# A change to a kernel

A Trainium2 kernel in raw Bass. Each change is traced through the code before it is run; then its result is given, and at the end why.

## The inputs

From the reference program:

~~~python
D_MODEL = 1024
BATCH = 1
SEQ = 256
DEPTH = 2
N_META = 16
BLOCK = 128
PAD = BLOCK - N_META
MLA_HEADS = 8
MLA_NOPE = 64
MLA_ROPE = 32
MLA_QK = MLA_NOPE + MLA_ROPE
MLA_V = 64
Q_LORA = 384
KV_LORA = 256
ROPE_BASE = 10000.0
FOX_HEADS = 8
FOX_DIM = 64
CONV_WIDTH = 3
D_FF = 4 * D_MODEL
EPS = 1e-6
NEG = -1e30
N_EVEN = (DEPTH + 1) // 2
N_ODD = DEPTH // 2
ATTN_SPLITS = (Q_LORA, KV_LORA, MLA_ROPE, FOX_HEADS * FOX_DIM, FOX_HEADS * FOX_DIM, FOX_HEADS * FOX_DIM, FOX_HEADS)
ATTN_IN = Q_LORA + KV_LORA + MLA_ROPE + 3 * FOX_HEADS * FOX_DIM + FOX_HEADS
MIX_OUT = MLA_HEADS * MLA_V + FOX_HEADS * FOX_DIM
N_MIXERS = 2
N_ATTN_LAYERS = (DEPTH + 1) // 2
N_MLSTM_LAYERS = DEPTH // 2
DA_HEADS = 8
DA_HEAD_DIM = 64
DA_V_DIM = 2 * DA_HEAD_DIM
DA_PROJ = 3 * DA_HEADS * 2 * DA_HEAD_DIM
Q_BLOCK = 128
REL_BUCKETS = 32
REL_MAX_DIST = 128
ML_HEADS = 4
ML_V_DIM = D_MODEL // ML_HEADS
ML_QK_DIM = ML_V_DIM // 2
ML_CHUNK = 64
CONV_WIDTH_2 = 4
D_FF_2 = 4 * D_MODEL
def setup_inputs(seed=0):
    out = dict(first_inputs(seed))
    for name, value in second_inputs(seed + 1).items():
        if name != "x":
            out[name + "_2"] = value
    return out
def setup_inputs(seed=0):
    import zlib
    import numpy as np
    out = dict(_drawn_inputs(seed))
    spreads = {}
    factors = {'g_mix': 3.331,
     'g_mlp': 3.057,
     'g_cq': 8.0,
     'g_ckv': 8.0,
     'g_q_mla': 8.0,
     'g_k_mla': 8.0,
     'g_q_fox': 8.0,
     'g_k_fox': 8.0,
     'b_forget': 64.0,
     'attn_lambda_q1_2': 200.0,
     'attn_lambda_k1_2': 3.395,
     'attn_lambda_q2_2': 23.208,
     'mlstm_norm_2': 13.216,
     'mlstm_b_i_2': 200.0,
     'mlstm_conv_b_2': 200.0,
     'mlstm_head_norm_2': 128.321,
     'rel_bias_2': 4.664,
     'attn_norm_2': 8.0,
     'attn_lambda_k2_2': 8.0,
     'attn_subln_2': 8.0,
     'mlp_norm_2': 8.0,
     'mlstm_conv_w_2': 4.613}
    for name, (base, spread) in spreads.items():
        noise = np.random.default_rng([zlib.crc32(name.encode()), seed]).standard_normal(out[name].shape)
        drawn = base * np.exp(spread * noise) if base else spread * noise
        out[name] = __import__('jax').numpy.asarray(drawn.astype(out[name].dtype))
    for name, factor in factors.items():
        out[name] = (out[name] * factor).astype(out[name].dtype)
    return out
~~~

## The kernel

This version passes the check below. Parts that the changes do not touch are left out, as marked.

~~~python
from contextlib import ExitStack
import concourse.bass as bass
from concourse import mybir
F32 = mybir.dt.float32
F32R = mybir.dt.float32r
ALU = mybir.AluOpType
ACT = mybir.ActivationFunctionType
P = 128
D = 1024
KB = D // P
N_META, SEQ = 16, 256
T = N_META + SEQ
HALO = N_META - 2
FF = 4 * D
FB = FF // P
EPS = 1e-6
# ... lines 17 to 19 left out
TQ = 96
NT = 3
HEADS = 8
NOPE, ROPE, QK, DV = 64, 32, 96, 64
Q_LORA, KV_LORA = 384, 256
CQB, CKVB = Q_LORA // P, KV_LORA // P
FOX = 64
# ... lines 27 to 29 left out
S = SEQ
TS = S // P
# ... lines 32 to 36 left out
RAW = 4
RING = 4
PSR = 4
MISC = 4
# ... lines 41 to 74 left out
def plan():
    blocks, groups, base = [], 0, {}
    def add(stage, kind, count, per_group):
        nonlocal groups
        base[stage] = (len(blocks), groups)
        for n in range(count):
            blocks.append((kind, groups + n // per_group, n % per_group))
        groups += -(-count // per_group)
# ... lines 83 to 99 left out
    add("up2", "std", FB, 2)
    add("dn2", "std", FB, 2)
    add("m_in", "std", 4, 2)
    add("m_gate", "gate", 1, 1)
# ... lines 104 to 110 stand in the diff
VEC_B = [("attn_norm_2", 8, P), ("attn_subln_2", 1, P), ("mlstm_norm_2", 8, P), ("mlstm_conv_w_2", 32, P),
         ("mlstm_conv_b_2", 8, P), ("mlstm_head_norm_2", 8, P), ("mlp_norm_2", 16, P), ("final_norm_2", 8, P),
         ("mlstm_b_i_2", 1, ML_HEADS), ("mlstm_b_f_2", 1, ML_HEADS)]
def rows_of(vecs):
    at, n = {}, 0
    for name, r, _ in vecs:
        at[name] = n
        n += r
    return at, n
def build(nc, d, out):
    blocks, base = plan()
    n_blocks = len(blocks)
    B = {k: v[0] for k, v in base.items()}
    G = {k: v[1] for k, v in base.items()}
# ... lines 125 to 130 left out
    O, total = {}, 0
    for name, n in counts:
        O[name] = total
        total += n
    row_a, na = rows_of(VEC_A)
    row_b, nb = rows_of(VEC_B)
    FULL, HALOED, LAST = (0, T), (HALO, T - HALO), (N_META, S)
    GAIN = [("a", row_a["g_mix"]), ("a", row_a["g_mlp"]), ("a", row_a["g_mix"] + 8), ("a", row_a["g_mlp"] + 8),
            ("b", row_b["attn_norm_2"]), ("b", row_b["mlp_norm_2"]), ("b", row_b["mlstm_norm_2"]),
            ("b", row_b["mlp_norm_2"] + 8), ("b", row_b["final_norm_2"])]
    MLP = [HALOED, LAST, LAST, LAST]
    UPW = [d["w_mlp_up"][0], d["w_mlp_up"][1], d["mlp_w1_2"][0], d["mlp_w1_2"][1]]
# ... lines 143 to 148 stand in the diff
            return ctx.enter_context(nc.semaphore(name))
        PS = ctx.enter_context(nc.psum_tensor("PS", [P, 8, 512], F32))
        raw = [sb(f"raw{i}", [P, 2 * D]) for i in range(RAW)]
        whi = [sb(f"whi{i}", [P, D], F32R) for i in range(RING)]
        wlo = [sb(f"wlo{i}", [P, D], F32R) for i in range(RING)]
        h = sb("h", [P, KB * T])
        x2, y2 = sb("x2", [P, KB * 2 * T], F32R), sb("y2", [P, KB * 2 * T], F32R)
        xh, xl, yh, yl = (x2, 0), (x2, T), (y2, 0), (y2, T)
        ident, ones = sb("ident", [P, P]), sb("ones", [P, P])
# ... lines 158 to 160 left out
        lnv, rstd, rstd2 = sb("lnv", [P, T]), sb("rstd", [P, T]), sb("rstd2", [P, T])
        sq, acc = sb("sq", [P, 2, T]), sb("acc", [P, T])
        act_r, act_s = sb("act_r", [P, 2, T]), sb("act_s", [P, 2, T])
        tmp = sb("tmp", [P, 2, T])
        lam = sb("lam", [P, 12])
        rel_dram = nc.dram_tensor("rel_dram", (HEADS, 3 * P), F32, kind="Internal").ap()
        rel_many = nc.dram_tensor("rel_many", (P, HEADS * 3 * P), F32, kind="Internal").ap()
# ... lines 168 to 173 stand in the diff
            onehot, rel = sb("onehot", [BUCKETS + 1, 3 * P], F32, s), sb("rel", [BUCKETS + 1, HEADS], F32, s)
            rel_rows = sb("rel_rows", [HEADS, 3 * P], F32, s)
# ... lines 176 to 213 left out
            m_h, m_sq = sb("m_h", [P, 2, 2, S], F32, s), sb("m_sq", [P, 2, S], F32, s)
            m_em, m_d, m_rs = sb("m_em", [P, 2, S], F32, s), sb("m_d", [P, 2, S], F32, s), sb("m_rs", [P, 2, S], F32, s)
# ... lines 216 to 222 stand in the diff
            d_rt d_rtok d_zero d_hi d_lo d_s d_max d_exp d_ratio d_first d_prob d_t d_pt d_o d_osq d_ss d_ln d_rs d_res lam_dot lam_exp lam_done
            ms_done mg_zero m_scaled mq_first mq_conv mq_conv_odd mq_odd_step mq_log mq_arg mq_exp mq_done ms_log ms_arg m_vt m_vtok mg_abs mg_ln mg_rows mg_t mg_u
            m_bc m_arg m_w m_causal m_s m_pr m_nd m_em m_abs m_dmax m_rden m_hn m_hsq m_ss m_ln m_rs m_out""".split()
        Z = {n: sem(n) for n in names}
        w_hi, w_lo, w_used, psum_read = Z["w_hi"], Z["w_lo"], Z["w_used"], Z["psum_read"]
        block = ctx.enter_context(nc.Block())
        def std(ap):
            return ap.rearrange("p (k c) -> p k c", k=KB)
        def raw_view(b):
            kind, g, j = blocks[b]
# ... lines 233 to 235 left out
            if kind == "flog":
                return std(r[:, 0:KB * HEADS])
            if kind == "gate":
                return r[:, 0:KB * 2 * ML_HEADS].rearrange("p (k a c) -> p k a c", k=KB, a=2)
            if kind == "half":
# ... lines 241 to 246 stand in the diff
            r = buf[b % RING]
            if kind == "std":
                return std(r[:, :])
            if kind == "flog":
                return std(r[:, :])[:, :, 0:HEADS]
            if kind == "gate":
# ... lines 253 to 258 stand in the diff
            return view[:, half * n:half * n + n]
        def at(buf, n, tok):
            if isinstance(buf, tuple):
                return buf[0][:, bass.ds(n * (2 * T) + (buf[1] + tok[0]), tok[1])]
            return buf[:, bass.ds(n * T + tok[0], tok[1])]
# ... lines 264 to 281 left out
        def gain(n, k):
            which, col = GAIN[n]
            return (vec_a if which == "a" else vec_b)[:, bass.ds(k + col, 1)]
# ... lines 285 to 290 left out
        def kpn(w):
            return w.rearrange("(k p) n -> p k n", p=P)
# ... lines 293 to 321 left out
        T_BANK, A_O_BANK, SIDE = 5, 6, 7
# ... lines 323 to 348 left out
            return (act_r, act_s)[j // 2 % 2][:, j % 2, 0:S]
        def d_zs(j):
# ... lines 351 to 356 stand in the diff
            return hd, i, t0, rows, t0 + rows
        @block.sync
        def _(sp):
            def load(g, src, i=0, width=2 * P, kbs=KB):
                if g >= RAW:
                    sp.wait_ge(w_lo, i + (last_block[g - RAW] + 1))
                dst = raw[g % RAW][:, 0:kbs * width].rearrange("p (k c) -> p k c", k=kbs)
                sp.dma_start(dst, src).then_inc(raw_ready[g % RAW], 16)
            def linear(stage, w, cols):
                for n, c in enumerate(cols):
                    load(G[stage] + n, kpn(w)[:, :, c:c + 2 * P])
            def mlp(m):
# ... lines 369 to 374 stand in the diff
                        w = kpn(DNW[m][kc * D:(kc + 1) * D, :])
                        load(G[f"dn{m}"] + jj, w[:, :, bass.ds(i * (4 * P) + ng * 2 * P, 2 * P)], i * 16)
            wa = d["w_in_attn"][0]
            sp.dma_start(x_tok[:, :, :], d["x"][0].rearrange("(a p) n -> p a n", p=P)).then_inc(Z["x_in"], 16)
            sp.dma_start(meta_tok[:, :], d["meta_tokens"]).then_inc(Z["x_in"], 16)
            sp.dma_start(vrow_a[:, :], d["v_rows_a"]).then_inc(Z["vec_in"], 16)
            sp.dma_start(vrow_b[:, :], d["v_rows_b"]).then_inc(Z["vec_in"], 16)
# ... lines 382 to 400 left out
            for n, z in enumerate(M_Z[0:M_GATE:2] + M_Z[M_GATE + 1::2]):
                if n == 2:
                    load(G["m_gate"], kpn(wm)[:, :, COL_GATES:COL_GATES + 2 * ML_HEADS], width=2 * ML_HEADS)
                c = z * P + (0 if z < KB else D if z < 2 * KB else -D)
                load(G["m_in"] + n if n < 2 else G["m_rest"] + n - 2, kpn(wm)[:, :, c:c + 2 * P])
            linear("m_out", d["mlstm_w_out_2"][0], range(0, D, 2 * P))
# ... lines 407 to 415 stand in the diff
            def split_hi(b, i=0, per=8):
                if b >= n_blocks:
                    return
                g = blocks[b][1]
                act.wait_ge(raw_ready[g % RAW], i * (16 * (per // 2 // RAW)) + 16 * (g // RAW + 1))
                if b >= RING:
                    act.wait_ge(w_used, i * per + (b - RING + 1))
                A(part_view(whi, b), raw_view(b), ACT.Copy).then_inc(w_hi, 1)
            def split_hi_half(b, half):
                if half == 0:
                    g = blocks[b][1]
                    act.wait_ge(raw_ready[g % RAW], 16 * (g // RAW + 1))
                    act.wait_ge(w_used, b - RING + 1)
# ... lines 429 to 431 left out
            def rms(idx, dst, width, count, done, upto):
                act.wait_ge(Z["norm_mm"], idx + 1)
                A(lnv[:, 0:count], PS[:, MISC, 0:count], ACT.Ln, bias=eps[:, 0:1], scale=1.0 / width).then_inc(Z["norm_ln"], 1)
                act.wait_ge(Z["norm_ln"], idx + 1)
                A(dst[:, 0:count], lnv[:, 0:count], ACT.Exp, scale=-0.5).then_inc(done, 1)
                act.wait_ge(done, upto)
            def norm(n, tok):
                rms(n, rstd, D, tok[1], Z["rstd_ready"], n + 1)
            def hold(i):
                if not isinstance(i, int):
                    act.nop(nofuse=True)
            def residual(n, k, tok, ready, i=0):
# ... lines 444 to 451 stand in the diff
                A(sq[:, k % 2, 0:tok[1]], at(h, kk, tok), ACT.Square).then_inc(Z["sq_ready"], 1)
            def out_proj(stage, n, tok):
                for j in range(KB):
                    if j < KB - 1:
                        split_hi(B[stage] + j + RING)
                    residual(n, j, tok, (psum_read, O[stage] + j + 1))
                split_hi(B[stage] + KB - 1 + RING)
            def mlp(m, tok):
                up, dn, c0 = f"up{m}", f"dn{m}", FB * m
                with act.Fori(0, FB // 8) as i:
                    for j in range(8):
                        if m:
                            split_hi(B[up] + j + RING, i, 8)
                            act.wait_ge(psum_read, i * 8 + (O[up] + j + 1))
                            act.wait_ge(Z["hid_sq"], i * 8 + (c0 + j + 1))
                            A(act_r[:, j % 2, 0:S], tmp[:, j % 2, 0:S], ACT.Relu).then_inc(Z["relu_done"], 1)
                            act.wait_ge(Z["relu_done"], i * 8 + (c0 - FB + j + 1))
                        else:
                            act.wait_ge(w_used, i * 8 + (B[up] + j + 1))
                            act.wait_ge(Z["hid_sq"], i * 8 + (c0 + j + 1))
                            A(act_r[:, j % 2, 0:tok[1]], PS[:, bank(up, j), 0:tok[1]], ACT.Relu).then_inc(psum_read, 1)
                            act.wait_ge(psum_read, i * 8 + (O[up] + j + 1))
# ... lines 474 to 496 stand in the diff
            act.dma_start(rel[0:BUCKETS, :], d["rel_bias_2"]).then_inc(Z["rel_in"], 16)
            for n, name in enumerate(("attn_lambda_q1_2", "attn_lambda_k1_2", "attn_lambda_q2_2", "attn_lambda_k2_2")):
                act.dma_start(lam_in[:, n, :], bass.AP(d[name].tensor, 0, [[0, P], [1, DV]])).then_inc(Z["lam_in_s"], 16)
# ... lines 500 to 506 left out
            A(lam[:, 2:4], lam[:, 0:2], ACT.Exp).then_inc(Z["lam_exp"], 1)
# ... lines 508 to 513 left out
            def fox_square(u):
# ... lines 515 to 517 left out
                A(asq[:, u % 4, :], a_z(z_in(FOX_J[u]))[:, 0:T], ACT.Square).then_inc(Z["hsq_ready"], 1)
            def mla_square(v):
                rows = QK if v % 4 < 2 else NOPE
                if v % 2:
                    act.wait_ge(w_used, B["a_uq0"] + v // 2 + 1)
                else:
                    act.wait_ge(Z["a_half"], v // 2 + 1)
                A(asq[0:rows, v % 4, :], PS[0:rows, a_bank(O["a_uk"] + v), 0:T], ACT.Square).then_inc(Z["hsq_ready"], 1)
            def head_rstd(u):
# ... lines 527 to 530 left out
                A(ars[:, u % 4, :], PS[:, MISC, 0:T], ACT.Ln, bias=eps[:, 0:1] if fox else 0.0,
                  scale=1.0 / FOX if fox else 1.0 / QK).then_inc(Z["hln"], 1)
# ... lines 533 to 538 left out
            def a_exp(n):
                hd, i, t0, rows, w = a_tile(n)
# ... lines 541 to 543 left out
                A(a_e[0:rows, n % 3, 0:w], a_sm[0:rows, n % 2, 0:w], ACT.Exp, bias=a_st[0:rows, 1, n:n + 1], scale=-1.0,
                  accum_out=a_st[0:rows, 2, n:n + 1]).then_inc(Z["a_exp"], 1)
# ... lines 546 to 624 left out
            def d_exp(n):
# ... lines 626 to 628 left out
                for m in range(2):
                    A(d_map(d_e, n, m), d_map(d_sm, n, m), ACT.Exp, scale=-1.0, bias=d_st[:, 1, 2 * n + m:2 * n + m + 1],
                      accum_out=d_st[:, 2, 2 * n + m:2 * n + m + 1]).then_inc(Z["d_exp"], 1)
# ... lines 632 to 818 left out
            gate_exp(6)
            gate_exp(7)
# ... lines 821 to 831 stand in the diff
            steps = [0]
            def step(ins):
                steps[0] += 1
                ins.then_inc(Z["dve_step"], 1)
                dve.wait_ge(Z["dve_step"], steps[0])
            def mul(o, a, b):
                return V.tensor_tensor(o, a, b, ALU.mult)
            def stt(o, a, s, b, op0, op1):
                return V.scalar_tensor_tensor(out=o, in0=a, scalar=s, in1=b, op0=op0, op1=op1)
            def refine(idx, r, width, count):
                t, r = rstd2[:, 0:count], r[:, 0:count]
                stt(t, PS[:, MISC, 0:count], width * EPS, r, ALU.add, ALU.mult).then_inc(Z["norm_read"], 1)
                dve.wait_ge(Z["norm_read"], idx + 1)
# ... lines 845 to 847 left out
            def norm(n, tok, squared=False):
                dve.wait_ge(Z["rstd_ready"], n + 1)
                refine(n, rstd, D, tok[1])
                if squared:
                    step(mul(rstd2[:, 0:tok[1]], rstd[:, 0:tok[1]], rstd[:, 0:tok[1]]))
            def split_lo(b, i=0, per=8):
                if b >= n_blocks:
                    return
                dve.wait_ge(w_hi, i * per + (b + 1))
                V.tensor_tensor(part_view(wlo, b), raw_view(b), f32(part_view(whi, b)), ALU.subtract).then_inc(w_lo, 1)
            def split_lo_half(b, half):
                dve.wait_ge(w_hi, b + 1)
                ins = V.tensor_tensor(half_view(part_view(wlo, b), half), half_view(raw_view(b), half),
                                      f32(half_view(part_view(whi, b), half)), ALU.subtract)
# ... lines 862 to 869 stand in the diff
                    .then_inc(Z["x_ready"], 1)
            def halves(o, bk):
                return V.tensor_reduce(o, PS[:, bk, :].rearrange("p (a t) -> p t a", a=2), mybir.AxisListType.X, ALU.add)
            def out_proj(stage, n, tok):
                for j in range(KB):
                    dve.wait_ge(w_used, B[stage] + j + 1)
                    if n == 1:
                        V.tensor_tensor(at(h, j, tok), PS[:, bank(stage, j), 0:tok[1]], at(h, j, tok), ALU.add).then_inc(psum_read, 1)
                    else:
                        b = bank(stage, j)
                        V.tensor_tensor(tmp[:, j % 2, 0:S], PS[:, b, 0:S], at(h, j, tok), ALU.add).then_inc(Z["out_half"], 1)
                        dve.wait_ge(Z["out_half"], KB * (n // 2 - 1) + j + 1)
                        V.tensor_tensor(at(h, j, tok), PS[:, b, S:2 * S], tmp[:, j % 2, 0:S], ALU.add).then_inc(psum_read, 1)
                    if j < KB - 1:
                        split_lo(B[stage] + j + RING)
                    low_part(n, j, tok)
                split_lo(B[stage] + KB - 1 + RING)
            def mlp(m, tok):
                up, dn, c0 = f"up{m}", f"dn{m}", FB * m
                with dve.Fori(0, FB // 8) as i:
                    def hid_low(j):
                        dve.wait_ge(Z["hid_hi"], i * 8 + (c0 + j + 1))
                        dve.wait_ge(Z["hid_sq"], i * 8 + (2 + c0 + j + 1))
                        V.tensor_tensor(hid(hl, i * 8 + j, tok[1]), act_s[:, j % 2, 0:tok[1]],
                                        f32(hid(hh, i * 8 + j, tok[1])), ALU.subtract).then_inc(Z["hid_ready"], 1)
                    for j in range(8):
                        if m:
                            dve.wait_ge(w_used, i * 8 + (B[up] + j + 1))
                            if m > 1 or j > 1:
                                dve.wait_ge(Z["relu_done"], i * 8 + (c0 - FB + j - 1))
                            halves(tmp[:, j % 2, 0:S], bank(up, j)).then_inc(psum_read, 1)
                            if j:
                                hid_low(j - 1)
                        split_lo(B[up] + j + RING, i, 8)
# ... lines 904 to 939 stand in the diff
            V.memset(rel[BUCKETS:BUCKETS + 1, :], NEG).then_inc(Z["const_set"], 1)
            for n in range(2):
                V.memset(tmp[:, n, :], 0.0).then_inc(Z["hid_ready"], 1)
# ... lines 943 to 947 left out
            V.tensor_scalar(rel_rows[:, :], PS[0:HEADS, 2, 0:3 * P], float(DV) ** 0.5, None, ALU.mult).then_inc(Z["pro_ev"], 1)
            for k in range(KB):
                dve.wait_ge(Z["pro_t"], N_PRO + k + 1)
                V.tensor_copy(at(h, k, FULL), PS[:, 4 + k % 4, 0:T]).then_inc(Z["pro_ev"], 1)
# ... lines 952 to 959 left out
            for n in range(2):
                V.tensor_tensor_reduce(out=lam_tmp[:, n, :], in0=lam_in[:, 2 * n, :], in1=lam_in[:, 2 * n + 1, :], scale=1.0,
                                       scalar=0.0, op0=ALU.mult, op1=ALU.add, accum_out=lam[:, n:n + 1]).then_inc(Z["lam_dot"], 1)
# ... lines 963 to 1018 left out
            def a_max(n):
                hd, i, t0, rows, w = a_tile(n)
# ... lines 1021 to 1050 left out
            def a_turn(n):
                hd, i, t0, rows, w = a_tile(n)
# ... lines 1053 to 1055 left out
                src = PS[0:TQ, T_BANK, 0:(i + 1) * TQ].rearrange("p (k t) -> p k t", t=TQ)[:, :, 0:rows]
                dst = a_pT[:, n % 2, 0:(i + 1) * TQ].rearrange("p (k t) -> p k t", t=TQ)[:, :, 0:rows]
                V.tensor_copy(dst, src).then_inc(Z["a_pt"], 1)
            def a_scale(hd):
# ... lines 1060 to 1063 left out
                part = slice(NT * hd, NT * hd + NT)
# ... lines 1065 to 1077 left out
            sums = PS[:, MISC, 0:T]
# ... lines 1079 to 1135 left out
                    V.tensor_tensor(at(yl, bl, FULL), PS[:, SIDE, 0:T], f32(at(yh, bl, FULL)), ALU.subtract).then_inc(Z["y_ready"], 1)
# ... lines 1137 to 1179 left out
                    V.tensor_tensor(at(yl, f, LAST), cs[:, f % 2, :], f32(at(yh, f, LAST)), ALU.subtract).then_inc(Z["y_ready"], 1)
# ... lines 1181 to 1224 left out
                V.tensor_tensor(at(yl, hd, LAST), d_o[:, hd % 2, :], f32(at(yh, hd, LAST)), ALU.subtract).then_inc(Z["y_ready"], 1)
# ... lines 1226 to 1327 left out
                V.tensor_tensor(yv[0], m_h[:, hd % 2, :, :], f32(yv[1]), ALU.subtract).then_inc(Z["y_ready"], 1)
# ... lines 1329 to 1411 left out
            m_gated(3)
            m_y_low(3)
# ... lines 1414 to 1426 stand in the diff
            def sums(n, count, loop=False):
                if n >= 1:
                    pool.wait_ge(Z["norm_mm"], n - 1 + 1)
                Gp.memset(acc[:, 0:count], 0.0).then_inc(Z["acc_ready"], 1)
                def add(k, i=0):
                    if n in (3, 5, 7) and k < KB - 1:
                        pool.wait_ge(w_used, B[("c_out", "d_out", "m_out")[n // 2 - 1]] + k + 2)
                        pool.wait_ge(Z["x_ready"], 8 * n + k + 1)
                    elif n in (2, 4, 6) and k < 3:
                        pool.wait_ge(w_used, i * 16 + (B[f"dn{n // 2 - 1}"] + (8, 15, 16)[k]))
                    pool.wait_ge(Z["sq_ready"], i * 4 + (8 * n + k + 1))
                    pool.wait_ge(Z["acc_ready"], i * 4 + (9 * n + k + 1))
                    Gp.tensor_tensor(acc[:, 0:count], acc[:, 0:count], sq[:, k % 2, 0:count], ALU.add).then_inc(Z["acc_ready"], 1)
                if loop:
                    with pool.Fori(0, 2) as i:
                        for k in range(4):
                            add(k, i)
                else:
                    for k in range(KB):
                        add(k)
            def squares(m, count):
                up = f"up{m}"
                with pool.Fori(0, FB // 8) as i:
                    for j in range(8):
                        if m:
                            pool.wait_ge(Z["relu_done"], i * 8 + (FB * (m - 1) + j + 1))
                        else:
                            pool.wait_ge(psum_read, i * 8 + (O[up] + j + 1))
                        pool.wait_ge(Z["hid_ready"], i * 8 + (FB * m + j + 1))
# ... lines 1456 to 1488 left out
            for m in (1, 2, 3):
# ... lines 1490 to 1500 left out
                if m == 2:
                    def conv_pool(u):
# ... lines 1503 to 1505 left out
                        pool.wait_ge(psum_read, O["m_in"] + j + 1)
                        Gp.tensor_scalar(acc_f, z_f, vb("mlstm_conv_w_2", 3 * KB + f), vb("mlstm_conv_b_2", f),
                                         ALU.mult, ALU.add).then_inc(Z["mq_odd_step"], 1)
# ... lines 1509 to 1516 left out
                    def silu_pool(c):
                        f = M_Z[QK_AT[c]]
                        pool.wait_ge(Z["mq_exp"], c + 1)
                        Gp.tensor_tensor(zb(mqk, f), zb(mqk, f), zb(mt1, f), ALU.mult).then_inc(Z["mq_done"], 1)
# ... lines 1521 to 1529 left out
                    silu_pool(2)
                    silu_pool(3)
# ... lines 1532 to 1538 stand in the diff
            def product(b, k, cols, xs_hi, xs_lo, dst, first, last):
                whi_b, wlo_b = cols(whi[b % RING], k), cols(wlo[b % RING], k)
                mm(dst, whi_b, xs_hi, start=first, stop=False)
# ... lines 1542 to 1548 left out
            def free_bank(stage, o, i=0):
                back = 3 if stage == "d_in" or stage == "d_out" and o < 3 else PSR
                if O[stage] + o >= back:
                    pe.wait_ge(psum_read, i + (O[stage] + o - back + 1))
            def linear(stage, j, xhi, xlo, tok, ready=None, i=0, o=None, pair=False):
# ... lines 1554 to 1556 left out
                pe.wait_ge(w_lo, i + (b + 1))
# ... lines 1558 to 1566 left out
                last.then_inc(w_used, 1)
            def linear_first(stage, xhi, xlo, tok, ready, i=0):
                order = ready[1]
                for some in (order[:-1], order[-1:]):
                    for j in range(2):
# ... lines 1572 to 1580 left out
                        if some[-1] is order[-1]:
                            last.then_inc(w_used, 1)
            def x_blocks(n):
                return Z["x_ready"], [(k, 8 * n + k + 1) for k in range(KB)]
            def norm(n, count, src=None):
                idx = n
                if n == 1:
                    pe.wait_ge(Z["hln"], HEADS + N_MLA)
                pe.wait_ge(Z["acc_ready"], 9 * n + 9)
                if idx >= 1:
                    pe.wait_ge(Z["norm_read"], idx)
                mm(PS[:, MISC, 0:count], ones[:, :], acc[:, 0:count], start=True, stop=True).then_inc(Z["norm_mm"], 1)
# ... lines 1593 to 1601 left out
            def mlp(m, tok):
                up, dn = f"up{m}", f"dn{m}"
                with pe.Fori(0, FB // 8) as i:
                    if m == 0:
                        linear_first(up, xh, xl, tok, x_blocks(1), i * 8)
# ... lines 1607 to 1612 stand in the diff
                        o, b = 2 * ng + n, B[dn] + j
                        if kc == 0:
                            free_bank(dn, o, i * 4)
                        pe.wait_ge(w_lo, i * 16 + (b + 1))
                        pe.wait_ge(Z["hid_ready"], 2 + FB * m + KB * (kc + 1))
                        for k in range(KB):
                            kk = kc * KB + k
# ... lines 1620 to 1624 left out
                        last.then_inc(w_used, 1)
# ... lines 1626 to 1628 left out
            nc.tensor.transpose(PS[:, 0, 0:na], vrow_a[:, :], ident[0:na, 0:na]).then_inc(Z["pro_t"], 1)
            nc.tensor.transpose(PS[:, 1, 0:nb], vrow_b[:, :], ident[0:nb, 0:nb]).then_inc(Z["pro_t"], 1)
            pe.wait_ge(Z["rel_in"], 32)
            mm(PS[0:HEADS, 2, 0:3 * P], rel[:, :], onehot[:, :], start=True, stop=True).then_inc(Z["pro_t"], 1)
# ... lines 1633 to 1658 left out
            def a_up(v):
                o, b = O["a_uk"] + v, B["a_uq0"] + v // 2
                kbs, first = (CQB, 0) if v % 4 < 2 else (CKVB, CQB)
# ... lines 1662 to 1668 left out
            def a_part(stage, q, ks):
# ... lines 1670 to 1673 left out
                for k in ks:
                    pe.wait_ge(Z["y_ready"], k + 1 + (4 if stage == "a_om" else 0))
                    kk = k + (0 if stage == "a_om" else 4)
# ... lines 1677 to 1680 left out
            def head_sums(u):
# ... lines 1682 to 1689 left out
                rows = P if u < HEADS else QK + 1 if u % 4 < 2 else NOPE + 1
# ... lines 1691 to 1718 left out
            def a_scores(n):
                hd, i, t0, rows, w = a_tile(n)
# ... lines 1721 to 1730 left out
            def a_transpose(n):
                hd, i, t0, rows, w = a_tile(n)
# ... lines 1733 to 1739 left out
            def a_output(n):
                hd, i, t0, rows, w = a_tile(n)
# ... lines 1742 to 1819 left out
            def d_values_in(j):
# ... lines 1821 to 1823 left out
                for a in range(TS):
                    rows = (N_META + a * P, P)
                    dst = PS[:, bank("d_in", j - half + a), 0:S]
                    if half == 0:
                        free_bank("d_in", j + a)
                    for kk in range(KB // 2):
                        k = half * (KB // 2) + kk
                        first, final = k == 0, k == KB - 1
                        w_h, w_l = (w[b % RING][:, kk * 2 * P:(kk + 1) * 2 * P] for w in (whi, wlo))
# ... lines 1833 to 1842 left out
            def d_scores(n):
# ... lines 1844 to 1852 left out
                dst = PS[:, d_score_bank(n), 0:2 * w].rearrange("p (m s) -> p m s", m=2)
# ... lines 1854 to 1988 left out
            def m_out(j, ks):
# ... lines 1990 to 1993 left out
                for k in ks:
                    pe.wait_ge(Z["y_ready"], 24 + k // 2 + 1)
                    last = paired(b, k, at(yh, k, LAST), both(yh, k, LAST), PS[:, bank("m_out", j), :], k == 0, k == KB - 1)
                if ks[-1] == KB - 1:
                    last.then_inc(w_used, 1)
            linear_first("m_in", xh, xl, LAST, x_blocks(6))
            norm(6, S)
            for j in range(2, M_BLOCKS):
                linear("m_in", j, xh, xl, LAST)
                if j == ROW_AT[0]:
                    pe.wait_ge(Z["mg_rows"], 1)
                    pe.wait_ge(Z["norm_read"], 7)
# ... lines 2006 to 2020 left out
                for j in range(M_TAIL):
                    m_out(j, ks)
# ... lines 2023 to 2037 stand in the diff
    import concourse.bacc as _bacc
    from concourse import mybir as _mybir
    from concourse.bass_utils import run_bass_kernel_spmd as _run
    turned = _np.r_[NOPE + ROPE // 2:QK, NOPE:NOPE + ROPE // 2]
    def rows(vecs):
        table = []
        for name, r, w in vecs:
            part = _np.zeros((r, P), _np.float32)
# ... lines 2046 to 2067 left out
~~~

## The check

Each version is built for the chip and then run in the instruction-level simulator with its race detector on. The run must end, and the outputs must be finite and agree with the reference within bounds. A version can fail by a data race, a semaphore race, a deadlock, NaN or inf, wrong values, a read of memory that it has not written, or a refusal by the build. The simulator fills memory that was never written with NaN and refuses most reads of bytes that still belong to an earlier tile. The race detector takes semaphore waits and drains, with what follows from them, as order. Queue order serves between TensorE's matmuls and transposes, except in the row-tile case below; on another engine it does not order a compute instruction's write after an earlier compute instruction's read, whatever the distance. It also counts as data races, when nothing orders them, two engines on one PSUM bank and 32-partition quadrant, reads included; two matmuls from different row tiles of one tiling mode into one bank and quadrant; and two Pool instructions in which different Q7 cores both read or both write the same 16 partitions, the cores being counted from each operand's start partition. A wait on an engine's compute instruction covers its earlier compute instructions. Most reads of SBUF or PSUM bytes last written under another tensor's name are refused, padding included.

## Change 1, to the kernel above

~~~diff
--- before.py
+++ after.py
@@ -104,7 +104,7 @@
     add("m_rest", "std", 20, 2)
     add("m_out", "std", KB, 2)
     add("up3", "std", FB, 2)
-    add("dn3", "std", FB, 2)
+    add("dn3", "row", FB, 2)
     return blocks, base
 VEC_A = [("g_mix", 16, P), ("g_mlp", 16, P), ("g_cq", CQB, P), ("g_ckv", CKVB, P), ("conv_w", 24, P),
          ("g_q_mla", 1, QK), ("g_k_mla", 1, QK), ("g_q_fox", 1, FOX), ("g_k_fox", 1, FOX), ("b_forget", 1, HEADS)]
@@ -143,6 +143,7 @@
     DNW = [d["w_mlp_down"][0], d["w_mlp_down"][1], d["mlp_w2_2"][0], d["mlp_w2_2"][1]]
     with ExitStack() as ctx:
         D_KEYS = 6
+        HALF, O_ACT = D // 2, 384
         def sb(name, shape, dt=F32, at=ctx):
             return at.enter_context(nc.sbuf_tensor(name, shape, dt))
         def sem(name):
@@ -168,6 +169,9 @@
         with ExitStack() as s:
             hid2 = sb("hid2", [P, FB * 2 * (T - HALO)], F32R, s)
             hh, hl = (hid2, 0), (hid2, 1)
+            h_tok, o_tok, o_out = (sb(n, [P, TS, D], F32, s) for n in ("h_tok", "o_tok", "o_out"))
+            o_gain, o_sq = sb("o_gain", [P, D], F32, s), sb("o_sq", [P, HALF], F32, s)
+            o_sums, o_st = sb("o_sums", [P, TS, 2], F32, s), sb("o_st", [P, 6, TS], F32, s)
         N_Z = 8
         with ExitStack() as s:
             x_tok, meta_tok = sb("x_tok", [P, TS, D], F32, s), sb("meta_tok", [N_META, D], F32, s)
@@ -216,7 +220,7 @@
         raw_ready = [sem(f"raw_ready{i}") for i in range(RAW)]
         names = """w_hi w_lo w_used psum_read const_in vec_in x_in lam_in_s rel_in rel_out mask_in rel_spread bias_in sel_in
             relu_done dn_scaled out_half cs_ready const_set pool_set pro_t pro_ev h_ready x_hi x_ready sq_ready acc_ready norm_mm norm_ln norm_read rstd_ready
-            y_hi y_ready hid_hi hid_sq hid_ready dve_step out_n out_t out_left out_right out_sent
+            y_hi y_ready hid_hi hid_sq hid_ready dve_step out_gain_in out_rt out_r2 out_tr out_sum out_y out_g out_sq out_base out_ln out_u out_rs out_left out_right out_sent
             c_hi c_lo c_sq c_sum c_row c_ln gq_set fg_abs fg_ln fg_rows fg_sent
             hsq_ready hss hln hrs hnorm vt_t vt_ev
             a_s a_max a_exp a_t a_pt a_o a_half a_on a_ot cc_w0 cc_acc cc_y
@@ -241,6 +245,8 @@
                 return r[:, :].rearrange("p (k c) -> p k c", k=KB // 2)[:, :, j * 2 * P:(j + 1) * 2 * P]
             if kind == "tok":
                 return std(r[:, :])[:, j * (KB // 2):(j + 1) * (KB // 2), :]
+            if kind == "row":
+                return r[:, j * D:(j + 1) * D].rearrange("p (k c) -> p k c", k=2)
             return r[:, 0:(CQB if kind == "uq" else CKVB) * 2 * P]
         def part_view(buf, b):
             kind = blocks[b][0]
@@ -253,6 +259,8 @@
                 return std(r[:, :])[:, :, 0:64].rearrange("p k (a c) -> p k a c", a=2)[:, :, :, 0:ML_HEADS]
             if kind in ("half", "tok"):
                 return r[:, :].rearrange("p (k c) -> p k c", k=KB // 2)
+            if kind == "row":
+                return r[:, :].rearrange("p (k c) -> p k c", k=2)
             return r[:, 0:(CQB if kind == "uq" else CKVB) * 2 * P]
         def half_view(view, half):
             n = view.shape[1] // 2
@@ -351,6 +359,10 @@
             return (act_r, act_s)[j // 2 % 2][:, :, 0:S]
         def tiles_at(table, s):
             return [n for n, at_step in enumerate(table) if at_step == s]
+        def o_bank(c, a):
+            return (O["up3"] + FB - 4 + 2 * c + a + 1) % PSR
+        def o_cols(c):
+            return slice(c * HALF, (c + 1) * HALF)
         def a_tile(n):
             hd, i = n // NT, n % NT
             t0, rows = tiles96()[i]
@@ -369,6 +381,11 @@
                 with sp.Fori(0, FB // 8) as i:
                     for jj in range(4):
                         load(G[f"up{m}"] + jj, kpn(UPW[m])[:, :, bass.ds(i * D + jj * 2 * P, 2 * P)], i * 8)
+                if m == 3:
+                    for g in range(16):
+                        rows = slice(g % 8 * HALF, (g % 8 + 1) * HALF)
+                        load(G["dn3"] + g, kpn(DNW[m][rows, :])[:, :, o_cols(g // 8)], width=4 * P, kbs=4)
+                    return
                 with sp.Fori(0, 2) as i:
                     for jj in range(8):
                         ng, kc = jj // 4, jj % 4
@@ -407,9 +424,10 @@
             mlp(3)
             for a in range(TS):
                 sp.wait_ge(Z["out_left"], a + 1)
+                sp.dma_start(out[0, a * P:(a + 1) * P, 0:O_ACT], o_out[:, a, 0:O_ACT]).then_inc(Z["out_sent"], 16)
                 sp.wait_ge(Z["out_right"], a + 1)
-                sp.dma_start(out[0, a * P:(a + 1) * P, :], x_tok[:, a, :]).then_inc(Z["out_sent"], 16)
-            sp.wait_ge(Z["out_sent"], 16 * TS)
+                sp.dma_start(out[0, a * P:(a + 1) * P, O_ACT:D], o_out[:, a, O_ACT:D]).then_inc(Z["out_sent"], 16)
+            sp.wait_ge(Z["out_sent"], 2 * 16 * TS)
         @block.scalar
         def _(act):
             A = nc.scalar.activation
@@ -444,8 +462,7 @@
                 kk = i * 4 + k
                 act.wait_ge(ready[0], i * 4 + ready[1])
                 hold(i)
-                if n < 8:
-                    A(at(xh, kk, tok), at(h, kk, tok), ACT.Copy, scale=gain(n, kk)).then_inc(Z["x_hi"], 1)
+                A(at(xh, kk, tok), at(h, kk, tok), ACT.Copy, scale=gain(n, kk)).then_inc(Z["x_hi"], 1)
                 if 9 * n + k > 1:
                     act.wait_ge(Z["acc_ready"], i * 4 + (9 * n + k))
                     hold(i)
@@ -474,23 +491,26 @@
                             split_hi(B[up] + j + RING, i, 8)
                         A(hid(hh, i * 8 + j, tok[1]), act_r[:, j % 2, 0:tok[1]], ACT.Square).then_inc(Z["hid_hi"], 1)
                 norm(2 * m + 1, tok)
-                def down(i):
+                if m == 3:
+                    for j in range(FB):
+                        split_hi(B[dn] + j + RING)
+                        if j == 18:
+                            for a in range(TS):
+                                out_square(0, a)
+                    return
+                with act.Fori(0, 2) as i:
                     for j in range(16):
                         if j < 15:
-                            split_hi(B[dn] + j + RING + (16 * i if m == 3 else 0), 0 if m == 3 else i, 16)
+                            split_hi(B[dn] + j + RING, i, 16)
                         if j % 8 >= 6:
                             o = 2 * (j // 8) + j % 8 - 6
-                            if m == 3:
-                                residual(8, 4 * i + o, tok, (Z["h_ready"], 8 * m + 4 * i + o + 1))
-                            else:
-                                residual(2 * m + 2, o, tok, (Z["h_ready"], 8 * m + o + 1), i)
-                    split_hi(B[dn] + 15 + RING + (16 * i if m == 3 else 0), 0 if m == 3 else i, 16)
-                if m == 3:
-                    for i in range(2):
-                        down(i)
-                else:
-                    with act.Fori(0, 2) as i:
-                        down(i)
+                            residual(2 * m + 2, o, tok, (Z["h_ready"], 8 * m + o + 1), i)
+                    split_hi(B[dn] + 15 + RING, i, 16)
+            def out_square(c, a):
+                act.wait_ge(Z["out_y"], TS * c + a + 1)
+                if 2 * c + a:
+                    act.wait_ge(Z["out_sq"], TS * c + a)
+                A(o_sq[:, :], o_tok[:, a, o_cols(c)], ACT.Square, accum_out=o_sums[:, a, c:c + 1]).then_inc(Z["out_sq"], 1)
             nc.scalar.preload_act_table_set("natural_log_exp_and_others")
             act.dma_start(ident[:, :], d["c_ident"]).then_inc(Z["const_in"], 16)
             act.dma_start(onehot[:, :], d["c_onehot"]).then_inc(Z["rel_in"], 16)
@@ -821,11 +841,20 @@
             split_hi(B["m_in"] + 24 + RING)
             m_y_hi(3)
             out_proj("m_out", 7, LAST)
+            act.wait_ge(w_used, B["up3"])
+            act.dma_start(o_gain[:, :], bass.AP(d["v_rows_b"].tensor, row_b["final_norm_2"] * P, [[0, P], [1, D]]))\
+                .then_inc(Z["out_gain_in"], 16)
             mlp(3, LAST)
-            norm(8, LAST)
+            act.wait_ge(Z["out_base"], 2)
             for a in range(TS):
-                act.wait_ge(Z["out_t"], 2 * a + 1)
-                A(x_tok[:, a, 0:512], PS[:, 2 * a, :], ACT.Copy).then_inc(Z["out_left"], 1)
+                out_square(1, a)
+                act.wait_ge(Z["out_sq"], TS + a + 1)
+                A(o_st[:, 3, a:a + 1], o_sums[:, a, 1:2], ACT.Ln, bias=o_st[:, 1, a:a + 1], scale=1.0 / D).then_inc(Z["out_ln"], 1)
+                act.wait_ge(Z["out_ln"], 2 * a + 1)
+                A(o_st[:, 3, a:a + 1], o_st[:, 3, a:a + 1], ACT.Exp, scale=-0.5).then_inc(Z["out_ln"], 1)
+                act.wait_ge(Z["out_rs"], 2 * a + 2)
+                act.wait_ge(Z["out_g"], TS + a + 1)
+                A(o_out[:, a, 0:O_ACT], o_out[:, a, 0:O_ACT], ACT.Copy, scale=o_st[:, 3, a:a + 1]).then_inc(Z["out_left"], 1)
         @block.vector
         def _(dve):
             V = nc.vector
@@ -862,8 +891,6 @@
                 if half:
                     ins.then_inc(w_lo, 1)
             def low_part(n, k, tok, i=0):
-                if n == 8:
-                    return
                 kk = i * 4 + k
                 dve.wait_ge(Z["x_hi"], i * 4 + (8 * n + k + 1))
                 stt(at(xl, kk, tok), at(h, kk, tok), gain(n, kk), f32(at(xh, kk, tok)), ALU.mult, ALU.subtract)\
@@ -904,36 +931,64 @@
                         if not m or j == 7:
                             hid_low(j)
                 norm(2 * m + 1, tok, True)
-                def down(i):
-                    c, r = (i, 0) if m == 3 else (0, i)
+                if m == 3:
+                    for j in range(FB):
+                        split_lo(B[dn] + j + RING)
+                        if j == 2:
+                            dve.wait_ge(Z["out_rt"], 1)
+                            V.tensor_copy(o_st[:, 0, :], PS[:, MISC, 0:TS]).then_inc(Z["out_r2"], 1)
+                        if j < 16:
+                            out_turned(j // 4, j % 4)
+                        if j == 17:
+                            dve.wait_ge(Z["out_r2"], 1)
+                            dve.wait_ge(Z["out_tr"], 16)
+                            dve.wait_ge(Z["out_gain_in"], 16)
+                            for a in range(TS):
+                                out_tile(0, a)
+                            for a in range(TS):
+                                out_gained(0, a)
+                        if j == 20:
+                            dve.wait_ge(Z["out_sq"], 2)
+                            V.tensor_scalar(o_st[:, 1, :], o_sums[:, :, 0], 1.0 / D, EPS, ALU.mult, ALU.add).then_inc(Z["out_base"], 1)
+                            dve.wait_ge(Z["out_base"], 1)
+                            V.tensor_scalar(o_st[:, 2, :], o_st[:, 1, :], -0.5, None, ALU.mult).then_inc(Z["out_base"], 1)
+                    return
+                with dve.Fori(0, 2) as i:
                     for j in range(16):
-                        o = 4 * c + 2 * (j // 8) + j % 8 - 6
+                        o = 2 * (j // 8) + j % 8 - 6
                         if j % 8 >= 6:
-                            dve.wait_ge(w_used, r * 16 + (B[dn] + 16 * c + j + 1))
+                            dve.wait_ge(w_used, i * 16 + (B[dn] + j + 1))
                             t = tmp[:, o % 2, 0:tok[1]]
                             if m:
                                 halves(t, bank(dn, o)).then_inc(psum_read, 1)
-                                dve.wait_ge(psum_read, r * 4 + (O[dn] + o + 1))
+                                dve.wait_ge(psum_read, i * 4 + (O[dn] + o + 1))
                                 mul(t, t, rstd2[:, 0:S]).then_inc(Z["dn_scaled"], 1)
-                                dve.wait_ge(Z["dn_scaled"], r * 4 + (KB * (m - 1) + o + 1))
+                                dve.wait_ge(Z["dn_scaled"], i * 4 + (KB * (m - 1) + o + 1))
                             else:
                                 mul(t, PS[:, bank(dn, o), 0:tok[1]], rstd2[:, 0:tok[1]]).then_inc(psum_read, 1)
-                                dve.wait_ge(psum_read, r * 4 + (O[dn] + o + 1))
-                            V.tensor_tensor(at(h, r * 4 + o, tok), tmp[:, o % 2, 0:tok[1]], at(h, r * 4 + o, tok), ALU.add)\
+                                dve.wait_ge(psum_read, i * 4 + (O[dn] + o + 1))
+                            V.tensor_tensor(at(h, i * 4 + o, tok), tmp[:, o % 2, 0:tok[1]], at(h, i * 4 + o, tok), ALU.add)\
                                 .then_inc(Z["h_ready"], 1)
                         if j % 8 < 6:
-                            split_lo(B[dn] + 16 * c + j + RING, r, 16)
+                            split_lo(B[dn] + j + RING, i, 16)
                         else:
-                            low_part(2 * m + 2, o, tok, r)
+                            low_part(2 * m + 2, o, tok, i)
                         if j % 8 == 7:
-                            split_lo(B[dn] + 16 * c + j - 1 + RING, r, 16)
-                            split_lo(B[dn] + 16 * c + j + RING, r, 16)
-                if m == 3:
-                    for i in range(2):
-                        down(i)
-                else:
-                    with dve.Fori(0, 2) as i:
-                        down(i)
+                            split_lo(B[dn] + j - 1 + RING, i, 16)
+                            split_lo(B[dn] + j + RING, i, 16)
+            def out_turned(f, t):
+                src = h[32 * f:32 * f + 32, :].rearrange("p (k c) -> p k c", k=KB)
+                for a in range(TS):
+                    c = N_META + a * P + 32 * t
+                    V.transpose(h_tok[32 * t:32 * t + 32, a, :].rearrange("p (k c) -> p k c", k=KB)[:, :, 32 * f:32 * f + 32],
+                                src[:, :, c:c + 32]).then_inc(Z["out_tr"], 1)
+            def out_tile(c, a):
+                dve.wait_ge(Z["out_sum"], TS * c + a + 1)
+                stt(o_tok[:, a, o_cols(c)], PS[:, o_bank(c, a), :], o_st[:, 0, a:a + 1], h_tok[:, a, o_cols(c)], ALU.mult, ALU.add)\
+                    .then_inc(Z["out_y"], 1)
+            def out_gained(c, a):
+                dve.wait_ge(Z["out_y"], TS * c + a + 1)
+                mul(o_out[:, a, o_cols(c)], o_tok[:, a, o_cols(c)], o_gain[:, o_cols(c)]).then_inc(Z["out_g"], 1)
             V.memset(eps[:, 0:1], EPS).then_inc(Z["const_set"], 1)
             V.memset(eps[:, 1:2], 1e-37).then_inc(Z["const_set"], 1)
             V.memset(ones[:, :], 1.0).then_inc(Z["const_set"], 1)
@@ -1414,13 +1469,21 @@
             split_lo(B["m_in"] + 24 + RING)
             out_proj("m_out", 7, LAST)
             mlp(3, LAST)
-            norm(8, LAST)
-            dve.wait_ge(Z["sq_ready"], 9 * KB)
-            for k in range(KB):
-                stt(at(h, k, LAST), at(h, k, LAST), gain(8, k), rstd[:, 0:S], ALU.mult, ALU.mult).then_inc(Z["out_n"], 1)
+            dve.wait_ge(Z["out_base"], 2)
             for a in range(TS):
-                dve.wait_ge(Z["out_t"], 2 * a + 2)
-                V.tensor_copy(x_tok[:, a, 512:D], PS[:, 2 * a + 1, :]).then_inc(Z["out_right"], 1)
+                out_tile(1, a)
+                out_gained(1, a)
+                r, u, t = (o_st[:, n, a:a + 1] for n in (3, 4, 5))
+                dve.wait_ge(Z["out_sq"], TS + a + 1)
+                V.tensor_scalar(u, o_sums[:, a, 1:2], -0.5 / D, o_st[:, 2, a:a + 1], ALU.mult, ALU.add).then_inc(Z["out_u"], 1)
+                dve.wait_ge(Z["out_u"], a + 1)
+                dve.wait_ge(Z["out_ln"], 2 * a + 2)
+                stt(t, r, u, r, ALU.mult, ALU.mult).then_inc(Z["out_rs"], 1)
+                dve.wait_ge(Z["out_rs"], 2 * a + 1)
+                stt(r, t, 1.5, r, ALU.add, ALU.mult).then_inc(Z["out_rs"], 1)
+                dve.wait_ge(Z["out_rs"], 2 * a + 2)
+                dve.wait_ge(Z["out_g"], TS + a + 1)
+                V.tensor_scalar(o_out[:, a, O_ACT:D], o_out[:, a, O_ACT:D], r, None, ALU.mult).then_inc(Z["out_right"], 1)
         @block.gpsimd
         def _(pool):
             Gp = nc.gpsimd
@@ -1532,7 +1595,6 @@
                     conv_pool(2)
                     for c in range(4, KB):
                         silu_pool(c)
-            sums(8, S)
         @block.tensor
         def _(pe):
             mm = nc.tensor.matmul
@@ -1607,6 +1669,8 @@
                     for j in range(0 if m else 2, 8):
                         linear(up, j, xh, xl, tok, x_blocks(2 * m + 1) if j == 0 else None, i * 8, pair=m > 0)
                 norm(2 * m + 1, tok[1])
+                if m == 3:
+                    return
                 with pe.Fori(0, 2) as i:
                     for j in range(16):
                         ng, kc, n = j // 8, j % 8 // 2, j % 2
@@ -2023,15 +2087,38 @@
             for j in range(M_TAIL, KB):
                 m_out(j, range(KB))
             mlp(3, LAST)
-            norm(8, S)
-            pe.wait_ge(psum_read, total)
-            for a in range(TS):
-                for f in range(KB):
-                    pe.wait_ge(Z["out_n"], f + 1)
-                    last = nc.tensor.transpose(PS[:, 2 * a + f // 4, (f % 4) * P:(f % 4 + 1) * P],
-                                               h[:, f * T + N_META + a * P:f * T + N_META + (a + 1) * P], ident[:, :])
-                    if f % 4 == 3:
-                        last.then_inc(Z["out_t"], 1)
+            def out_block(c, j, a):
+                b = B["dn3"] + 16 * c + j
+                pe.wait_ge(w_lo, b + 1)
+                if j == 0:
+                    pe.wait_ge(psum_read, O["up3"] + FB - 3 + 2 * c + a)
+                if c == 0:
+                    pe.wait_ge(Z["hid_ready"], 2 + 3 * FB + 2 * j + 2)
+                for kk in range(2):
+                    k = 2 * j + kk
+                    w_h, w_l = (w[b % RING][:, kk * HALF:(kk + 1) * HALF] for w in (whi, wlo))
+                    x_h, x_l = (hid2[:, (2 * k + part) * S + a * P:(2 * k + part) * S + (a + 1) * P] for part in range(2))
+                    dst = PS[:, o_bank(c, a), :]
+                    mm(dst, x_h, w_h, start=k == 0, stop=False)
+                    mm(dst, x_h, w_l, start=False, stop=False)
+                    last = mm(dst, x_l, w_h, start=False, stop=k == FB - 1)
+                return last
+            for c in range(2):
+                whole = 16 if c == 0 else 16 - RING
+                for j in range(whole):
+                    for a in range(TS):
+                        last = out_block(c, j, a)
+                    last.then_inc(w_used, 1)
+                    if c == 0 and j == 4:
+                        pe.wait_ge(w_lo, B["dn3"] + RING + 1)
+                        pe.wait_ge(Z["norm_read"], 8)
+                        for a in range(TS):
+                            last = mm(PS[:, MISC, a:a + 1], rstd2[0:1, a * P:(a + 1) * P], ident[0:1, 0:1], start=True, stop=True)
+                        last.then_inc(Z["out_rt"], 1)
+                for a in range(TS):
+                    for j in range(whole, 16):
+                        last = out_block(c, j, a)
+                    last.then_inc(Z["out_sum"], 1)
 _OUT = (1, SEQ, D)
 def kernel(**inputs):
     import numpy as _np
~~~

### Trace

1. The diff, hunk by hunk.
- plan: `dn3` goes from "std" to "row", still 32 blocks in 16 groups.
- `HALF` = 512 and `O_ACT` = 384 are added.
- SBUF: `h_tok`, `o_tok`, `o_out` (8192 B each), `o_gain` 4096, `o_sq` 2048, `o_sums`, `o_st` join the stack of `hid2`.
- Semaphores: the `out_*` names change.
- `raw_view` and `part_view` get a "row" form; `o_bank` and `o_cols` are added.
- sync: `dn3` loads become 4 k-blocks by 512 columns; the output leaves in two pieces per token tile.
- scalar: `residual` loses `n < 8`; `mlp(3)` gets an unrolled down phase with `out_square`; the o_gain DMA and the tail are new.
- vector: the unrolled down phase of `mlp(3)`, `out_turned`, `out_tile`, `out_gained` and the tail are new; norm 8 goes.
- gpsimd: `sums(8, S)` goes.
- tensor: `mlp(3)` returns early; `out_block` uses tokens as stationary and weights as moving operand; the transposes to the output go.

2. Row load. `load(G["dn3"] + g, ..., width=4 * P, kbs=4)` gives `raw[g % RAW][:, 0:2048]` as 4 by 512. Element e holds k-block e // 512 and column e % 512. At g = 0 the rows are 0:512, columns 0:512; at g = 7, rows 3584:4096; at g = 15, the same rows with columns 512:1024. The "row" view takes j*1024 to (j+1)*1024, two whole k-blocks. That matches `w[b % RING][:, kk * HALF:(kk + 1) * HALF]`. The layout agrees, provided every dn3 block is split through the "row" view.

3. Is every one? The new scalar loop runs `split_hi(B[dn] + j + RING)`, j = 0..31. Its first block is dn3 number 4 and its last real one number 31; later ones return at `b >= n_blocks`. So blocks 0 to 3 are split elsewhere: in the up3 loop, by `split_hi(B[up] + j + RING, i, 8)` on scalar and `split_lo(B[up] + j + RING, i, 8)` on vector.

4. That loop by hand. It is `act.Fori(0, FB // 8)`, four trips, with a body emitted once. In the splits `i` enters only the waits: `i * (16 * (per // 2 // RAW))` and `i * per`. The views come from `blocks[b]` with b = B[up]+4 .. B[up]+11, all up3, all "std".
- Trip 0: up3 blocks 4 to 11, std data.
- Trip 2: up3 blocks 20 to 27, std data.
- Trip 3, j = 0..3: up3 blocks 28 to 31. j = 4..7: the waits are those of B[up]+32 to +35, dn3 blocks 0 to 3, but the instruction still has the std view. Raw slots agree: groups G[up]+4, +5 and G[up]+16, +17 are equal modulo 4.

5. What the std view does to row data. The std branch of `raw_view` is in left-out lines 233-235. Its content is fixed by the default load (8 k-blocks of 256 columns, two blocks a group) and by `part_view`'s `std(r[:, :])` of 8 by 128. Block j must take k*256 + j*128 + c into k*128 + c. For dn3 block 0, destination 128 receives raw element 256, which is k-block 0, column 256; PE reads it as column 128. Destination 512 receives raw 1024, k-block 2, column 0; PE reads it as k-block 1, column 0. Block 1 gets raw 128.. and the like. All four are permuted.

6. Could anything undo that? Scalar writes `whi` and vector writes `wlo` through the same views, so hi + lo reconstructs the permuted weights exactly. `out_block(0, 0..3, a)` uses them with the x blocks k = 0..7 in natural order. The new loops never redo blocks 0 to 3, and neither printed up loop has a branch on m == 3 around the split. The old dn3 was "std", so the final trip's view was right then. Hence for c = 0 (columns 0:512), 8 of 32 k-blocks are multiplied by misplaced weights, for all 256 tokens. The values are finite. They enter `o_tok`, and through `o_sums` also the norm of columns 512:1024.

7. Does another failure come earlier? Counts for a hang: vector at j = 17 waits `out_sum` 1, which needs all blocks 0 to 15 of c = 0; split_lo has by then reached block 21, so PE is supplied. Scalar at j = 18 waits `out_y`, posted by vector at j = 17. Vector at j = 20 waits `out_sq` 2, posted by scalar at j = 18. Scalar's last split, block 31, waits w_used B+28, met by c = 1's block 11 since `whole` = 12 gives 16 + 12. The cycle does not exist.

8. PSUM. `o_bank` gives (O+29, 30, 31, 32) % 4 for (c, a) = (0,0) to (1,1): four distinct banks. The waits are psum_read O+29 to O+32, so up3 outputs 28 to 31 must be those banks' last users. The `bank` function is left out, so the offset of 1 cannot be confirmed. MISC: PE waits norm_read 8 and w_lo of block 4, which vector posts after the `step` that squares `rstd2`; vector's copy waits `out_rt`. Ordered.

9. Increments on one instruction. At c = 0, `range(16, 16)` is empty, so `last` gets w_used once and out_sum twice. Whether the builder takes several increments on one matmul is not printed, and the Trainium skill does not say; it carries little weight.

10. SBUF reads and orders. `h_tok` is written by 16 calls of `out_turned`, two instructions each, 32 increments; `out_tr` 16 is waited at j = 17 when all 32 have been issued. Does 16 cover all? It covers only the first half by count. The next vector instruction, `out_tile(0, 0)`, reads `h_tok` columns 0:512. Yet j = 17's later `out_sum` wait rests on PE c = 0 finishing block 15, which needs w_lo from vector at j = 11 only; transposes stop at j = 15. Correction: `out_turned(j // 4, j % 4)` loops over a, so 2 × 16 = 32 increments indeed. Are the last ones covered otherwise? The split_lo at j = 17 waits w_hi for block 21, which waits w_used B+18, thus w_lo of block 17. Vector posts that at j = 13, covering instructions up to j = 12 or so. The transposes of j = 13..15 (f = 3, t = 1..3) are therefore not ordered before `out_tile` reads them.

11. How that reads: the VectorE page says the DRAIN does not make a same-engine read-after-write safe. But several vector instructions stand between j = 15's transposes and `out_tile`, and that page measures one intervening DVE op as removing the stale read. The check's text denies queue order for a write after an earlier read, and does not state it for a read after a write. `V.tensor_copy` on o_st waits `out_rt` and posts `out_r2`. So a race report is possible here, whereas step 6 is certain.

12. The rest. Newton: u = -0.5(mean + eps), t = r·u·r, r = (t + 1.5)·r, with waits `out_u`, `out_ln`, `out_rs`. Scalar writes 0:384 and vector 384:1024 of `o_out` after `out_g`. `o_gain` is loaded after w_used B["up3"] and read after `out_gain_in`. These close.

13. Weighing: the std view on dn3 blocks 0 to 3 gives wrong finite columns on every schedule. Next, the `out_tr` 16 count against 32 may be reported as a race. Last is the multiple increment. Forecast: wrong values, with a data race as the nearest rival.

Verdict before the run: it gives wrong values (chance of passing: 4 in 100).

### Result

The version was refused by the build.

~~~text
AssertionError: ran out of SBUF while allocating tensor o_out (dt.float32[128, 2, 1024]); need 8192B, have 5472B (base=223872, top=229344)
  line 2152, in kernel: build(nc, aps, out)
  line 172, in build: h_tok, o_tok, o_out = (sb(n, [P, TS, D], F32, s) for n in ("h_tok", "o_tok", "o_out"))
  line 172, in <genexpr>: h_tok, o_tok, o_out = (sb(n, [P, TS, D], F32, s) for n in ("h_tok", "o_tok", "o_out"))
  line 148, in sb: return at.enter_context(nc.sbuf_tensor(name, shape, dt))
~~~

## Trying a fix

The message says that `o_out` needs 8192 B a partition where 5472 remain, base 223872 and top 229344. The change's new lines set this off: `h_tok` and `o_tok` already took 16384 B above `hid2`. Behind `o_out` stand `o_gain` 4096, `o_sq` 2048, `o_sums` 16 and `o_st` 48, so 14400 B want 5472. A repair must save at least 8928 B. `out_tile(c, a)` is the last reader of its half row of `h_tok`, and `out_gained` waits for that tile's `out_y` before it writes, so `o_out` can be `h_tok`. That leaves 736 B missing. The squares are never read, and `h` is dead once the transposes before `out_y` have read it, so its first 512 columns take them. Both places are ordered by waits already there.

~~~diff
--- before.py
+++ after.py
@@ -170,6 +170,6 @@
             hid2 = sb("hid2", [P, FB * 2 * (T - HALO)], F32R, s)
             hh, hl = (hid2, 0), (hid2, 1)
-            h_tok, o_tok, o_out = (sb(n, [P, TS, D], F32, s) for n in ("h_tok", "o_tok", "o_out"))
-            o_gain, o_sq = sb("o_gain", [P, D], F32, s), sb("o_sq", [P, HALF], F32, s)
+            h_tok, o_tok = (sb(n, [P, TS, D], F32, s) for n in ("h_tok", "o_tok"))
+            o_out, o_gain = h_tok, sb("o_gain", [P, D], F32, s)
             o_sums, o_st = sb("o_sums", [P, TS, 2], F32, s), sb("o_st", [P, 6, TS], F32, s)
         N_Z = 8
@@ -511,5 +511,5 @@
                 if 2 * c + a:
                     act.wait_ge(Z["out_sq"], TS * c + a)
-                A(o_sq[:, :], o_tok[:, a, o_cols(c)], ACT.Square, accum_out=o_sums[:, a, c:c + 1]).then_inc(Z["out_sq"], 1)
+                A(h[:, 0:HALF], o_tok[:, a, o_cols(c)], ACT.Square, accum_out=o_sums[:, a, c:c + 1]).then_inc(Z["out_sq"], 1)
             nc.scalar.preload_act_table_set("natural_log_exp_and_others")
             act.dma_start(ident[:, :], d["c_ident"]).then_inc(Z["const_in"], 16)
~~~

The allocations after base 223872 are now 4096 + 16 + 48 = 4160 B, under 5472 even with small padding, so the build should pass this point. The new writes to `h` and `h_tok` follow `out_y`, which comes after their readers. A second fault very likely shows next: blocks 0 to 3 of `dn3` are still split through the std view of the up loop, as steps 4 to 6 found, and the wait for 16 of 32 `out_tr` increments may be reported as a race. Chance of passing: 4 in 100.

The patched version was refused by the build.

~~~text
AssertionError: I-14790: 2 semaphore updates (w_used, out_sum) on one instruction; bass accepts 1. The compiler would reject out_sum. Put out_sum on a later instruction.
  line 2152, in kernel: build(nc, aps, out)
  line 1598, in build: @block.tensor
  line 2121, in _: last.then_inc(Z["out_sum"], 1)
~~~

### A second try, on top of the first

The first cause was right and its patch held: allocation passes, and a fault hidden behind it shows. The message names `w_used` and `out_sum` on one instruction where one update is accepted. At c = 0 `whole` is 16, `range(whole, 16)` is empty, and `last` is still the matmul of block 15 that posted `w_used`. That post already ends both token tiles, so `out_tile(0, a)` can wait for `w_used` B["dn3"] + 16, and `out_sum` stays for c = 1. Two later faults are mended too. Blocks 0 to 3 go through the up loop's std view (step 6); loading groups 0 and 1 as 8 by 256, and reading 8 k-blocks by 128 columns, covers the same weights. `out_turned` posts 32 increments of `out_tr`, of which 16 were awaited.

~~~diff
--- before.py
+++ after.py
@@ -385,5 +385,8 @@
                     for g in range(16):
                         rows = slice(g % 8 * HALF, (g % 8 + 1) * HALF)
-                        load(G["dn3"] + g, kpn(DNW[m][rows, :])[:, :, o_cols(g // 8)], width=4 * P, kbs=4)
+                        if g < 2:
+                            load(G["dn3"] + g, kpn(DNW[m][0:D, :])[:, :, g * 2 * P:(g + 1) * 2 * P])
+                        else:
+                            load(G["dn3"] + g, kpn(DNW[m][rows, :])[:, :, o_cols(g // 8)], width=4 * P, kbs=4)
                     return
                 with sp.Fori(0, 2) as i:
@@ -942,5 +945,5 @@
                         if j == 17:
                             dve.wait_ge(Z["out_r2"], 1)
-                            dve.wait_ge(Z["out_tr"], 16)
+                            dve.wait_ge(Z["out_tr"], 32)
                             dve.wait_ge(Z["out_gain_in"], 16)
                             for a in range(TS):
@@ -984,5 +987,8 @@
                                 src[:, :, c:c + 32]).then_inc(Z["out_tr"], 1)
             def out_tile(c, a):
-                dve.wait_ge(Z["out_sum"], TS * c + a + 1)
+                if c:
+                    dve.wait_ge(Z["out_sum"], a + 1)
+                else:
+                    dve.wait_ge(w_used, B["dn3"] + 16)
                 stt(o_tok[:, a, o_cols(c)], PS[:, o_bank(c, a), :], o_st[:, 0, a:a + 1], h_tok[:, a, o_cols(c)], ALU.mult, ALU.add)\
                     .then_inc(Z["out_y"], 1)
@@ -2093,12 +2099,14 @@
                 if j == 0:
                     pe.wait_ge(psum_read, O["up3"] + FB - 3 + 2 * c + a)
+                early = c == 0 and j < RING
+                ks = range(KB) if early else range(2 * j, 2 * j + 2)
+                width, left = (P, j * P) if early else (HALF, 0)
                 if c == 0:
-                    pe.wait_ge(Z["hid_ready"], 2 + 3 * FB + 2 * j + 2)
-                for kk in range(2):
-                    k = 2 * j + kk
-                    w_h, w_l = (w[b % RING][:, kk * HALF:(kk + 1) * HALF] for w in (whi, wlo))
+                    pe.wait_ge(Z["hid_ready"], 2 + 3 * FB + ks[-1] + 1)
+                for kk, k in enumerate(ks):
+                    w_h, w_l = (w[b % RING][:, kk * width:(kk + 1) * width] for w in (whi, wlo))
                     x_h, x_l = (hid2[:, (2 * k + part) * S + a * P:(2 * k + part) * S + (a + 1) * P] for part in range(2))
-                    dst = PS[:, o_bank(c, a), :]
-                    mm(dst, x_h, w_h, start=k == 0, stop=False)
+                    dst = PS[:, o_bank(c, a), left:left + width]
+                    mm(dst, x_h, w_h, start=j == 0 and kk == 0, stop=False)
                     mm(dst, x_h, w_l, start=False, stop=False)
                     last = mm(dst, x_l, w_h, start=False, stop=k == FB - 1)
@@ -2116,5 +2124,5 @@
                             last = mm(PS[:, MISC, a:a + 1], rstd2[0:1, a * P:(a + 1) * P], ident[0:1, 0:1], start=True, stop=True)
                         last.then_inc(Z["out_rt"], 1)
-                for a in range(TS):
+                for a in range(TS if c else 0):
                     for j in range(whole, 16):
                         last = out_block(c, j, a)
~~~

No matmul carries two updates now, and the `w_used` count comes after both tiles of c = 0. In each bank only block 0's first matmul has start=True, so the other three column strips find clear bits, overwrite once and then add. The left-out std branch of `raw_view` and the `bank` offset remain unconfirmed. So does the order between the new tensors' first writes and older users of those bytes; these leave the pass somewhat likelier than not. Chance of passing: 60 in 100.

The patched version passed the check.

The run confirms that the patch cures the fault: all tensors fit and no instruction carries two updates. It was not run on a chip. No run tested the strip layout, the `out_tr` 32 wait or the `w_used` wait alone. The layout was written from a guess at the left-out std branch; the passed check agrees with that guess, but the lines are not printed. It gives up the "row" form for `dn3` blocks 0 to 3, and blocks 0 to 2 now wait for eight hidden blocks.

## Why change 1 failed

Two rules of the build decide: all live SBUF tensors together must fit below its top, and a matmul carries one semaphore update. Both come from the build's messages.

Before the change, the output went through `x_tok`, which belongs to another scope, and `h`, so nothing was added beside `hid2`. On TensorE, `out_t` was put on every fourth transpose, which had no other update.

A third rule is read from the code and was not seen failing by itself: the rolled up loop emits each of its splits with one fixed view, and `i` moves only the waits of that split. The last trip of the up loop therefore splits the next stage's first four blocks with the up stage's view. That was right while `dn3` was "std" too.

The patch needs no new bytes for `o_out` and the squares, leaves `out_sum` to c = 1, and loads those four blocks in the form in which the loop splits them.

On a chip. The build refuses this version, so no program exists and nothing reaches a chip.

The trace in hindsight. No step summed the space. Step 1 lists the 8192 B buffers and passes on, and step 12 closes "the rest" without it. The printed tensors live there come to 189232 B, and the growth of 30784 B makes 220016 B. The Trainium skill's SBUF page gives about 208 KiB usable, which is exceeded by about 7,100 B.

Step 9 saw the several increments on one matmul and gave them little weight, yet they refused the second build.

Steps 4 to 6 look sound, though no run showed wrong values: the patched version mends the view together with other lines. Step 10 rightly counts 32 increments against `out_tr` 16. A race there is likely but was not seen in a run, and the patched version waits for 32. Step 13 ranked run-time faults first and the increments last, although a build refusal precedes any run.

To carry over. When a change adds SBUF tensors, add up the bytes per partition of all tensors live with them, and compare the sum with the usable SBUF size on the skill page, before tracing any values or waits. The printed tensors give only a lower bound where lines are left out. Where an increment follows a loop, check that the loop can not be empty, since the increment then falls on an instruction that may already carry one.
